# A change to a kernel

A Trainium2 kernel in raw Bass. Each change is traced through the code before it is run; then its result is given, and at the end why.

## The inputs

From the reference program:

~~~python
D_MODEL = 1024
BATCH = 1
SEQ = 256
DEPTH = 1
MLA_HEADS = 8
MLA_Q_RANK = 384
MLA_KV_RANK = 256
MLA_NOPE = 64
MLA_ROPE = 32
MLA_V = 64
MLA_SCALE = 1.0 / math.sqrt(MLA_NOPE + MLA_ROPE)
ROPE_THETA = 10000.0
FOX_HEADS = 8
FOX_DIM = 64
FOX_SCALE = 1.0 / math.sqrt(FOX_DIM)
D_FF = 2816
CONV_WIDTH = 3
BLOCK_Q = 128
EPS = 1e-6
N_ADA = 6
IN_SPLITS = (
    MLA_Q_RANK,
    MLA_KV_RANK,
    MLA_ROPE,
    FOX_HEADS * FOX_DIM,
    FOX_HEADS * FOX_DIM,
    FOX_HEADS * FOX_DIM,
    FOX_HEADS,
    D_MODEL,
    D_MODEL,
)
D_IN = sum(IN_SPLITS)
IN_OFFSETS = tuple(int(v) for v in np.cumsum(IN_SPLITS)[:-1])
D_MIX = D_MODEL
D_CONV = D_MIX // 2
D_ATTN = D_MIX - D_CONV
CONV_GROUPS = 8
HEAD_DIM = 64
V_DIM = 2 * HEAD_DIM
N_HEADS = D_ATTN // V_DIM
Q_WIDTH = N_HEADS * 2 * HEAD_DIM
D_IN_2 = 3 * D_CONV + 2 * Q_WIDTH + N_HEADS * V_DIM
Q_BLOCK = 128
N_EXPERT_GROUPS = 4
EXPERTS_PER_GROUP = 8
TOP_K = 2
D_EXPERT = D_MODEL // 2
_drawn_inputs = setup_inputs
def setup_inputs(seed=0):
    out = dict(first_inputs(seed))
    for name, value in second_inputs(seed + 1).items():
        if name != "x":
            out[name + "_2"] = value
    return out
def setup_inputs(seed=0):
    import zlib
    import numpy as np
    out = dict(_drawn_inputs(seed))
    spreads = {}
    factors = {'q_norm_g': 3.365,
     'kv_norm_g': 2.671,
     'conv_b': 3.641,
     'q_norm_g_2': 2.728,
     'k_norm_g_2': 3.502,
     'lambda_k2_2': 3.998,
     'conv_out_g_2': 11.115,
     'attn_subln_g_2': 12.358,
     'ffn_norm_g_2': 5.17}
    for name, (base, spread) in spreads.items():
        noise = np.random.default_rng([zlib.crc32(name.encode()), seed]).standard_normal(out[name].shape)
        drawn = base * np.exp(spread * noise) if base else spread * noise
        out[name] = __import__('jax').numpy.asarray(drawn.astype(out[name].dtype))
    for name, factor in factors.items():
        out[name] = (out[name] * factor).astype(out[name].dtype)
    return out
~~~

## The kernel

This version passes the check below. Parts that the changes do not touch are left out, as marked.

~~~python
import math
from contextlib import ExitStack
import numpy as np
import concourse.bass as bass
from concourse import mybir
F32 = mybir.dt.float32
F32R = mybir.dt.float32r
I32 = mybir.dt.int32
ALU = mybir.AluOpType
ACT = mybir.ActivationFunctionType
AX_X = mybir.AxisListType.X
P = 128
SEQ = 256
TT = SEQ // P
D = 1024
KD = D // P
# ... lines 17 to 19 left out
HEADS = 8
# ... lines 21 to 23 left out
ATT = HEADS * VDIM
# ... lines 25 to 30 left out
N_HEADS2, HEAD2, V2 = 4, 64, 128
LAM_INIT = 0.8 - 0.6 * math.exp(0.0)
GROUPS, EPG, D_EXP = 4, 8, 512
EXPERTS = GROUPS * EPG
CAP = 64
PER_IT = 4
TURNS = EXPERTS // PER_IT
LG = GROUPS + EXPERTS
# ... lines 39 to 42 left out
ROW = {}
_at = 0
for _name, _n in (("b_ada", 48), ("mix_g", 8), ("q_g", 3), ("kv_g", 2), ("ffn_g", 8), ("fin_g", 8),
                  ("attn_g2", 8), ("conv_w2", 12), ("conv_out_g2", 4), ("subln", 1), ("ffn_g2", 8),
                  ("qg2", 1), ("kg2", 1), ("lam", 4)):
    ROW[_name] = _at
    _at += _n
assert _at <= P
# ... lines 51 to 58 stand in the diff
    for _ in range(3):
        e = math.floor(math.log2(rest))
        q = 2.0 ** (e - 7)
        parts.append(math.floor(rest / q) * q)
        rest -= parts[-1]
    return parts + [float(np.float32(rest))]
def build(nc, t, out):
    ctx = ExitStack()
    sems = {}
    def S(name):
        if name not in sems:
            sems[name] = ctx.enter_context(nc.semaphore(name))
        return sems[name]
    def sb(name, shape, dt=F32):
        return ctx.enter_context(nc.sbuf_tensor(name, shape, dt))
    with ctx:
        ps = ctx.enter_context(nc.psum_tensor("ps", [P, 8, 512], F32))
# ... lines 76 to 83 left out
        with nc.sbuf_tensor("hL", [P, KD, SEQ], F32R) as hL:
            pass
        slot7a = sb("slot7a", [P, KD * SEQ])
        hH = sb("hH", [P, KD, SEQ], F32R)
        aH = sb("aH", [P, 12, SEQ], F32R)
        aL = sb("aL", [P, 12, SEQ], F32R)
        xT = sb("xT", [P, KD, SEQ])
# ... lines 91 to 93 left out
        colT = sb("colT", [P, 3 * P])
# ... lines 95 to 103 left out
        ident = sb("ident", [P, P])
# ... lines 105 to 114 left out
        ms = sb("ms", [P, 16])
        rstd = sb("rstd", [P, 16])
        ssq = sb("ssq", [P, 4])
# ... lines 118 to 127 left out
        slot7b = wb[:, 0:2048]
# ... lines 129 to 135 left out
        n_sq = wb[:, 0:KD * SEQ].rearrange("p (k n) -> p k n", k=KD)
# ... lines 137 to 173 left out
        wr = sb("wr", [P, KD, LG])
        lg = wa[:, 2048:2048 + TT * LG].rearrange("p (t n) -> p t n", t=TT)
# ... lines 176 to 197 left out
        hnH = aH[:, 0:8, :].rearrange("p a b -> p (a b)").rearrange("p (t d) -> p t d", t=TT)
        hnL = aL[:, 0:8, :].rearrange("p a b -> p (a b)").rearrange("p (t d) -> p t d", t=TT)
        pick = hH[:, 0:2, :]
        xg = xT
# ... lines 202 to 204 left out
        eout = wa[:, 0:1024]
        put = wa[:, 1024:1536].rearrange("p (t n) -> p t n", t=TT)
        putT = wa[:, 1536:2048].rearrange("p (r n) -> p r n", r=2)
        y_acc = wb[:, 2048:4096].rearrange("p (t d) -> p t d", t=TT)
# ... lines 209 to 299 left out
        def _(sp):
            def load_rows():
                n_rows = 0
                sp.wait_ge(S("row_steps"), 1)
                def row_dma(r, src, c0=0, n=P):
                    i, p0 = divmod(r, P)
                    k = src.shape[0]
                    sp.dma_start(rows[p0:p0 + k, i, c0:c0 + n], src).then_inc(S("rows_loaded"), 16)
# ... lines 308 to 323 left out
            for i, it in enumerate(items):
                if i == RING1:
                    load_rows()
                if i >= RING1:
                    before = items[i - RING1]
                    if before["chunks"]:
                        sp.wait_ge(S("chunk_low"), before["c1"])
                    else:
                        sp.wait_ge(S("ada_used"), before["ada"])
                for c0, n, src in it["srcs"]:
                    sp.dma_start(slot_view(it)[:, :, c0:c0 + n], src).then_inc(S(f"slot{it['slot']}_loaded"), 16)
            def expert(w, e):
                return w[e] if isinstance(e, int) else w[bass.ds(e, 1)].rearrange("e p k n -> (e p) k n")
            def load(i, src, k0, kn, width, name):
                sp.dma_start(slot(i)[:, k0 * width:(k0 + kn) * width].rearrange("p (k n) -> p k n", k=kn), src[:, k0:k0 + kn, :])\
                    .then_inc(S(name), 16)
            def load_half7(dst, e, k0):
                sp.dma_start(dst.rearrange("p (k n) -> p k n", k=4), expert(w_gate, e)[:, k0:k0 + 4, :])\
                    .then_inc(S("slot7_loaded"), 16)
            def load_gates(e, odd):
# ... lines 344 to 346 left out
                else:
                    load(6, expert(w_gate, e), 0, KD, D_EXP, "slot6_loaded")
                    load_half7(slot7a[:], e + 1, 0)
                    load_half7(slot7b, e + 1, 4)
# ... lines 351 to 357 left out
            def load_downs(e):
                for half in range(2):
                    cs = slice(512 * half, 512 * half + 512)
                    for j in range(2):
                        to = slot(4 + j)[:, 2048 * half:2048 * half + 2048].rearrange("p (k n) -> p k n", k=4)
                        sp.dma_start(to, expert(w_downx, e + j)[:, :, cs]).then_inc(S(f"downs_half{half}"), 16)
            sp.wait_ge(S("k2_turned"), 2)
            load_downs(0)
            last = {it["slot"]: it for it in items}
            for i in sorted(last, key=lambda i: last[i]["c1"]):
                sp.wait_ge(S("chunk_low"), last[i]["c1"])
                if i < 2:
# ... lines 370 to 381 stand in the diff
                    load_ups(e)
                    sp.wait_ge(S("expert_used"), pair * 4 + used)
                    load_downs(e)
                sp.wait_ge(S("expert_used"), used + 1)
                load_gates(4, 0)
                up_and_down(1, 2)
                with sp.Fori(0, TURNS - 2) as g:
# ... lines 389 to 397 left out
            sp.wait_ge(S("npass_ready"), 1)
            n = sp.value_load(npass[0:1, 0:1], min_val=1, max_val=SEQ // CAP)
            with sp.If(n > 1):
                with sp.Fori(1, n) as p:
                    used = p * (4 * EXPERTS // 2)
                    sp.wait_ge(S("expert_used"), used - 7)
                    load_gates(0, 0)
                    sp.wait_ge(S("expert_used"), used - 2)
                    load_ups(0)
                    sp.wait_ge(S("expert_used"), used)
# ... lines 408 to 410 left out
            for i in range(4):
                hf, tt = divmod(i, 2)
                sp.wait_ge(S("y_sum"), n * (8 * TURNS) + (i + 1))
                sp.dma_start(out_v[:, tt, 512 * hf:512 * hf + 512], y_acc[:, tt, 512 * hf:512 * hf + 512]).then_inc(S("stored"), 16)
            sp.wait_ge(S("stored"), 64)
        @block.gpsimd
        def _(pool):
            chain = [0]
            def link(ins):
                chain[0] += 1
                ins.then_inc(S("pool_chain"), 1)
                pool.wait_ge(S("pool_chain"), chain[0])
# ... lines 423 to 449 left out
            pool.wait_ge(S("norm_ms"), 4)
            nc.gpsimd.tensor_tensor(rstd[:, TT:2 * TT], ms[:, TT:2 * TT], minus_half[:, 0:TT], ALU.pow)\
                .then_inc(S("norm_rstd"), 1)
# ... lines 453 to 461 left out
        def _(act):
            chain = [0]
            def link(ins):
                chain[0] += 1
                ins.then_inc(S("act_chain"), 1)
                act.wait_ge(S("act_chain"), chain[0])
            def split(name, a=0, b=None):
                it = IT[name]
                for ci in range(a, len(it["chunks"]) if b is None else b):
# ... lines 471 to 476 left out
                    nc.scalar.activation(wh[:, c % CHUNKS, 0:n], src, ACT.Copy).then_inc(S("chunk_high"), 1)
# ... lines 478 to 481 left out
            with nc.allow_non_contiguous_dma("few small rows"):
                act.dma_start(pos_i[:], t["positions"].rearrange("o (t p) -> p (o t)", p=P)).then_inc(S("misc_loaded"), 16)
                act.dma_start(bf_b[:], t["b_forget"].partition_broadcast(P) if t["b_forget"].ndim == 1 else
                              t["b_forget"][0].partition_broadcast(P)).then_inc(S("misc_loaded"), 16)
                act.dma_start(wr[:, :, 0:GROUPS], t["w_router_group_2"].rearrange("(k p) n -> p k n", p=P))\
                    .then_inc(S("misc_loaded"), 16)
                act.dma_start(wr[:, :, GROUPS:LG], t["w_router_expert_2"].rearrange("(k p) n -> p k n", p=P))\
                    .then_inc(S("misc_loaded"), 16)
            def norm_square(n, k, ready):
                act.wait_ge(S("xT_ready"), ready)
                nc.scalar.activation(n_sq[:, k, :], xT[:, k, :], ACT.Square).then_inc(S("norm_sq"), 1)
            def norm_squares(n):
                for k in range(KD):
                    norm_square(n, k, XT_BASE[n] + (k + 1 if n else k // 2 + 1))
            def norm_high(n, shift, k0=0, k1=KD):
                for k in range(k0, k1):
                    act.wait_ge(S("norm_t"), IN_BASE[n] + k + 1)
# ... lines 499 to 507 left out
            nc.scalar.activation(trig[:, 4], trig[:, 2], ACT.Sin, scale=0.5).then_inc(S("rope_steps"), 1)
# ... lines 509 to 514 left out
            for j, (c0, n) in enumerate(((0, Q_RANK), (Q_RANK, KV_RANK))):
                for tt in range(TT):
                    nc.scalar.activation(flatE[:, 4096 + 384 * (2 * j + tt):4096 + 384 * (2 * j + tt) + n],
                                         cqkv[:, tt, c0:c0 + n], ACT.Square,
                                         accum_out=ssq[:, 2 * j + tt:2 * j + tt + 1]).then_inc(S("lat_sq"), 1)
# ... lines 520 to 522 left out
            for i in range(2):
                nc.scalar.activation(fqT[:, 2 * i:2 * i + 2, :].rearrange("p a b -> p (a b)"), ps[:, IT["fq"]["acc"] + i, :],
                                     ACT.Copy, scale=FOX_SCALE).then_inc(S("fq_out"), 1)
# ... lines 526 to 528 left out
            for i in range(2):
                nc.scalar.activation(fkT[:, 2 * i:2 * i + 2, :].rearrange("p a b -> p (a b)"), ps[:, IT["fk"]["acc"] + i, :],
                                     ACT.Copy).then_inc(S("fk_out"), 1)
# ... lines 532 to 545 left out
            def uq_out(i):
                for tt in range(TT):
                    nc.scalar.activation(q_tok[:, tt, 4 * i:4 * i + 4, :].rearrange("p h n -> p (h n)"),
                                         ps[:, IT[f"uq{i}"]["acc"] + tt, 0:384], ACT.Copy).then_inc(S("uq_out"), 1)
            def ukv_out(i):
                for tt in range(TT):
# ... lines 552 to 554 left out
                    nc.scalar.activation(v_tok[:, tt, 256 * i:256 * i + 256].rearrange("p (h n) -> p h n", h=4),
                                         kv[:, :, NOPE:NOPE + VDIM], ACT.Copy).then_inc(S("ukv_out"), 1)
# ... lines 557 to 566 left out
            def gate_out(j):
# ... lines 568 to 570 left out
                for i in range(2):
                    nc.scalar.activation(sig[:, 4 * j + 2 * i:4 * j + 2 * i + 2, :].rearrange("p a b -> p (a b)"),
                                         ps[:, IT[f"g{j}"]["acc"] + i, :], ACT.Copy).then_inc(S("gate_out"), 1)
            split("g1", 0, 2)
            gate_out(0)
            for i in range(4):
                act.wait_ge(S("k_turned"), i + 1)
                nc.scalar.activation(kT[0:QK, 2 * i:2 * i + 2, :].rearrange("p a b -> p (a b)"), ps[0:QK, 6 + i % 2, :],
                                     ACT.Copy).then_inc(S("kT_out"), 1)
            def exps(a):
                act.wait_ge(S("att_max"), a + 1)
                for tt, (c0, n) in enumerate(((0, P), (P, 2 * P))):
                    v = prob_of(a)[:, c0:c0 + n]
                    nc.scalar.activation(v, v, ACT.Exp, bias=nmax[:, a % 4, tt:tt + 1],
                                         accum_out=rsum[:, a % 4, tt:tt + 1]).then_inc(S("att_exp"), 1)
            def turn_out(a):
# ... lines 587 to 589 left out
                nc.scalar.activation(pT[:, a % 2, :], ps[:, 4, 0:3 * P], ACT.Copy).then_inc(S("att_pT"), 1)
            def o_high(j):
                act.wait_ge(S("att_pv"), 2 * j + 2)
                nc.scalar.activation(aH[:, (j + 4) % 8, :], ps[:, 5 + j % 2, 0:SEQ], ACT.Copy).then_inc(S("o_high"), 1)
# ... lines 594 to 616 left out
            for m in range(KD):
# ... lines 618 to 620 left out
                nc.scalar.activation(hH[:, m, :], yF[:, m, :], ACT.Copy).then_inc(S("y_high"), 1)
# ... lines 622 to 626 left out
            def conv_first(j):
# ... lines 628 to 630 left out
                for m in range(4):
                    tile = 2 * j + m if m < 2 else FT + 2 * j + m - 2
                    nc.scalar.activation(conv[:, j % 2, m, :], ps[:, IT[f"up{j}"]["acc"] + m // 2, 256 * (m % 2):256 * (m % 2) + 256],
                                         ACT.Identity, scale=colT[:, ROW["conv_w2_ff"] + tile:ROW["conv_w2_ff"] + tile + 1],
                                         bias=colT[:, ROW["conv_b"] + tile:ROW["conv_b"] + tile + 1]).then_inc(S("conv_1"), 1)
# ... lines 636 to 639 left out
            def ff_high(j):
# ... lines 641 to 644 left out
                nc.scalar.activation(aH[:, k:k + 2, :], actF[:, j % 2], ACT.Copy).then_inc(S("ff_high"), 1)
# ... lines 646 to 673 left out
            nc.scalar.activation(sq2, q2, ACT.Square).then_inc(S("q2_sq"), 1)
# ... lines 675 to 678 left out
            nc.scalar.activation(sq2, k2, ACT.Square).then_inc(S("k2_sq"), 1)
# ... lines 680 to 682 left out
            for tt in range(TT):
                nc.scalar.activation(v2[:, tt, :], ps[:, IT["v2"]["acc"] + tt, :], ACT.Copy).then_inc(S("v2_out"), 1)
# ... lines 685 to 688 left out
            for i in range(2):
                nc.scalar.activation(cz[:, 2 * i:2 * i + 2, :].rearrange("p a b -> p (a b)"), ps[:, IT["xc"]["acc"] + i, :],
                                     ACT.Copy).then_inc(S("xc_out"), 1)
            for i in range(2):
                act.wait_ge(S("k2_turned"), i + 1)
                nc.scalar.activation(kT2[:, 2 * i:2 * i + 2, :].rearrange("p a b -> p (a b)"), ps[:, 6 + i, :], ACT.Copy,
                                     scale=colT[:, ROW["kg2"]:ROW["kg2"] + 1]).then_inc(S("kT2_out"), 1)
            N2 = 2 * N_HEADS2
            def turn_out2(h):
# ... lines 698 to 700 left out
                nc.scalar.activation(pT[:, h % 2, :], ps[:, 4, 0:3 * P], ACT.Copy).then_inc(S("diff_pT"), 1)
            w2c = ROW["conv_w2"]
            def squares_o2(h):
# ... lines 704 to 706 left out
                for tt in range(TT):
                    nc.scalar.activation(squares_junk[:, tt, :], o2[:, tt, h * V2:h * V2 + V2], ACT.Square,
                                         accum_out=ssq_o[:, h, tt:tt + 1]).then_inc(S("sub_sq"), 1)
            def high_o2(h):
                act.wait_ge(S("o2_turned"), h + 1)
                nc.scalar.activation(aH[:, 4 + h, :], ps[:, 5, 256 * (h % 2):256 * (h % 2) + 256], ACT.Copy,
                                     scale=sub8[:, 0:1]).then_inc(S("mix_high"), 1)
            exps(N1)
            exps(N1 + 1)
            for st in range(N2):
# ... lines 717 to 719 left out
                elif 5 <= st < 7:
# ... lines 721 to 729 left out
                if st == 4:
                    act.wait_ge(S("cg_out"), 2)
                    for m in range(4):
                        nc.scalar.activation(cy[:, m, :], cz[:, m, :], ACT.Copy, scale=colT[:, w2c + 8 + m:w2c + 9 + m])\
# ... lines 734 to 736 left out
            squares_o2(3)
            split("w2o_attn", 3)
            high_o2(3)
            act.wait_ge(S("cy_ready"), 2)
            nc.scalar.activation(csq, cy, ACT.Square).then_inc(S("cv_sq"), 1)
            split("w2o_conv", 0, 2)
            for m in range(4):
# ... lines 744 to 758 stand in the diff
            nc.scalar.activation(ed, ed, ACT.Exp).then_inc(S("e_exp"), 1)
# ... lines 760 to 767 stand in the diff
            with act.Fori(0, n) as p:
                with act.Fori(0, TURNS) as g:
                    turn = p * TURNS + g
                    act.wait_ge(S("put_turned"), turn + 1)
                    nc.scalar.activation(putT.rearrange("p a b -> p (a b)"), ps[:, 5, :], ACT.Copy).then_inc(S("putT_out"), 1)
                    for r in range(2):
                        act.wait_ge(S("expert_used"), turn * 8 + (4 * r + 1))
                        nc.scalar.activation(sg, ps[:, 0, :], ACT.Silu).then_inc(S("e_silu"), 1)
                        act.wait_ge(S("e_turned"), turn * 2 + (r + 1))
                        nc.scalar.activation(eactT.rearrange("p a b -> p (a b)"), ps[:, 2, :], ACT.Copy).then_inc(S("e_actT"), 1)
                        for hf in range(2):
                            act.wait_ge(S("expert_used"), turn * 8 + (4 * r + 3 + hf))
                            nc.scalar.activation(eout[:, 512 * hf:512 * hf + 512], ps[:, 3 + hf, :], ACT.Copy)\
                                .then_inc(S("e_out"), 1)
                    gather_out(turn * 4 + 4)
        @block.tensor
        def _(pe):
            def mm(o_, l, r, start, stop):
                return nc.tensor.matmul(o_, l, r, start=start, stop=stop, skip_group_check=True)
            def chunk(name, ci, xh, xl, by_token, banks=None, first=True, last=True, ready=None):
# ... lines 788 to 794 left out
                for kk in range(kn):
                    k = k0 + kk
                    if ready is not None:
                        pe.wait_ge(S(ready[0]), ready[1][k])
                    st, sp_ = first and k == 0, last and k == it["kn"] - 1
                    h = wh[:, c % CHUNKS, kk * n:(kk + 1) * n]
# ... lines 801 to 813 left out
                    else:
                        for m in range(n // P):
                            cs = slice(m * P, m * P + P)
# ... lines 817 to 839 left out
            def norm_sums(n, count, bank):
                rows_n = 2 if n == 2 else 1
                for k in range(KD):
                    pe.wait_ge(S("norm_sq"), SQ_BASE[n] + k + 1)
                    ins = mm(ps[0:rows_n, bank, 0:SEQ], gain_sq[:, k, :] if n == 2 else ones[:, 0:1], n_sq[:, k, :],
                             k == 0, k == KD - 1)
                ins.then_inc(S("norm_sum"), 1)
                pe.wait_ge(S("norm_row"), count)
                for tt in range(TT):
                    c0 = SEQ + rows_n * tt
                    ins = nc.tensor.transpose(ps[:, bank, c0:c0 + rows_n], n_row[0:rows_n, tt * P:tt * P + P],
                                              ident[0:rows_n, 0:rows_n])
                ins.then_inc(S("norm_turned"), 1)
            def norm_spread(ready, count, src, bank, c0=0):
                pe.wait_ge(S(ready), count)
                for tt in range(TT):
                    ins = mm(ps[:, bank, c0 + tt * P:c0 + tt * P + P], src[:, tt:tt + 1].to_broadcast([P, P]), ident[:],
                             c0 == 0 and tt == 0, True)
                ins.then_inc(S("norm_bc"), 1)
            pe.wait_ge(S("consts"), 1)
            pe.wait_ge(S("c_loaded"), 16)
            nc.tensor.transpose(ps[:, 6, 0:KD], c_rows[:], ident[0:KD, 0:KD]).then_inc(S("c_steps"), 1)
# ... lines 862 to 937 left out
            def scores(a):
# ... lines 939 to 950 left out
                ins.then_inc(S("att_logits"), 1)
            def turn(a):
# ... lines 953 to 991 left out
            pe.wait_ge(S("o_low"), HEADS)
# ... lines 993 to 1026 left out
            pe.wait_ge(S("xT_ready"), XT_BASE[4])
# ... lines 1028 to 1044 left out
            def scores2(a):
# ... lines 1046 to 1051 left out
                ins.then_inc(S("att_logits"), 1)
# ... lines 1053 to 1101 left out
            values2(N_HEADS2 - 1)
# ... lines 1103 to 1117 left out
                chunk("w2o_attn", ci, aH[:, 4:8], aL[:, 4:8], False, 0, True, False, o_in)
            pe.wait_ge(S("cv_rstd"), 1)
            for m in range(4):
                for tt in range(TT):
                    for g in range(2):
                        c0 = 8 * tt + 2 * m + g
                        ins = mm(ps[64 * g:64 * g + 64, 6 + m // 2, 256 * (m % 2) + P * tt:256 * (m % 2) + P * tt + P],
                                 rstd[:, c0:c0 + 1].to_broadcast([P, 64]), ident[:], tt == 0 and m % 2 == 0, True)
# ... lines 1126 to 1158 stand in the diff
            mm(ps[:, 7, 32:64], ones, s0, False, False)
# ... lines 1160 to 1173 stand in the diff
                        for tt in range(TT):
                            mm(o_, hnH[:, tt, k * P:k * P + P], pick[:, tt, :], kk == 0 and tt == 0, False)
                            ins = mm(o_, hnL[:, tt, k * P:k * P + P], pick[:, tt, :], False, tt == TT - 1)
                    ins.then_inc(S("gathered"), 1)
            def gate_weights(r, j, k):
# ... lines 1179 to 1185 stand in the diff
                with pe.Fori(0, TURNS) as g:
                    turn = p * TURNS + g
                    pe.wait_ge(S("put_half"), turn * 2 + 2)
                    for r in range(2):
                        for tt in range(TT):
# ... lines 1191 to 1197 stand in the diff
                                for j in range(2):
                                    pe.wait_ge(S(f"slot{j}_loaded"), turn * 16 + (base_loaded[j] + 16))
                            elif part == 0:
# ... lines 1201 to 1206 stand in the diff
                                    cs = slice(64 * (2 * r + j), 64 * (2 * r + j) + 64)
                                    w = gate_weights(r, j, k) if part == 0 else slot(2 + j)[:, D_EXP * k:D_EXP * k + D_EXP]
                                    ins = mm(ps[64 * j:64 * j + 64, part, :], xg[:, k, cs], w, k == 0, k == KD - 1)
                            ins.then_inc(S("expert_used"), 1)
                        pe.wait_ge(S("e_act"), turn * 2 + (r + 1))
                        for f in range(4):
                            ins = nc.tensor.transpose(ps[:, 2, f * P:f * P + P], eact[:, f * P:f * P + P], ident[:])
                        ins.then_inc(S("e_turned"), 1)
                        pe.wait_ge(S("e_actT"), turn * 2 + (r + 1))
                        for hf in range(2):
                            pe.wait_ge(S(f"downs_half{hf}"), turn * 64 + (32 * r + 32))
                            for k in range(4):
                                for j in range(2):
                                    w = slot(4 + j)[:, 512 * (4 * hf + k):512 * (4 * hf + k) + 512]
                                    ins = mm(ps[64 * j:64 * j + 64, 3 + hf, :], eactT[:, k, 64 * j:64 * j + 64], w,
                                             k == 0, k == 3)
                            ins.then_inc(S("expert_used"), 1)
                        pe.wait_ge(S("putT_out"), turn + 1)
                        for i in range(4):
                            hf, tt = divmod(i, 2)
                            if tt == 0:
                                pe.wait_ge(S("e_out"), turn * 4 + (2 * r + hf + 1))
                            if r == 1 or i >= 2:
                                pe.wait_ge(S("y_sum"), turn * 8 + (4 * r + 4 + i - 1))
                            mm(ps[:, 6 + i % 2, :], putT[:, r, P * tt:P * tt + P], eout[:, 512 * hf:512 * hf + 512],
                               True, True).then_inc(S("e_put"), 1)
                    gather(turn + 1)
        @block.vector
        def _(dve):
            chain = [0]
            V = nc.vector
            def link(ins):
                chain[0] += 1
                ins.then_inc(S("dve_chain"), 1)
                dve.wait_ge(S("dve_chain"), chain[0])
# ... lines 1242 to 1251 left out
            def mean_sq(dst, src, width, sem):
                V.tensor_scalar(dst, src, 1.0 / width, EPS, ALU.mult, ALU.add).then_inc(S(sem), 1)
            def norm_mean(n, count, bank):
                rows_n = 2 if n == 2 else 1
                dve.wait_ge(S("norm_sum"), count)
                V.tensor_copy(n_row[0:rows_n, :], ps[0:rows_n, bank, 0:SEQ]).then_inc(S("norm_row"), 1)
                dve.wait_ge(S("norm_turned"), count)
                cols = ps[:, bank, SEQ:SEQ + rows_n * TT].rearrange("p (t r) -> p r t", t=TT)
                mean_sq(ms[:, 0:TT], cols[:, 0, :], D, "norm_ms")
                return cols
            def norm_apply(n, bc, scale, shift):
                def low(k):
                    dve.wait_ge(S("norm_high"), IN_BASE[n] + k + 1)
# ... lines 1265 to 1269 left out
                    ins.then_inc(S("norm_in"), 1)
# ... lines 1271 to 1284 left out
            for i in range(4):
                dve.wait_ge(S("x_turned"), i + 1)
                V.tensor_copy(xT[:, 2 * i:2 * i + 2, :].rearrange("p a b -> p (a b)"), ps[:, 1 + i, :])\
                    .then_inc(S("xT_ready"), 1)
            dve.wait_ge(S("row_steps"), 2)
            V.tensor_copy(colT[:], ps[:, 0, 0:3 * P]).then_inc(S("row_steps"), 1)
            dve.wait_ge(S("row_steps"), 3)
            dve.wait_ge(S("misc_loaded"), 64)
# ... lines 1293 to 1299 left out
            link(V.tensor_scalar(trig[:, 1], trig[:, 1], magic, None, ALU.add))
            link(V.tensor_scalar(trig[:, 1], trig[:, 1], magic, None, ALU.subtract))
            cur = trig[:, 0]
            for part in two_pi_parts():
                link(V.scalar_tensor_tensor(out=trig[:, 2], in0=trig[:, 1], scalar=-part, in1=cur, op0=ALU.mult, op1=ALU.add))
                cur = trig[:, 2]
            pi_lo = float(np.nextafter(np.float32(math.pi), np.float32(0)))
            V.tensor_scalar(trig[:, 2], trig[:, 2], pi_lo, -pi_lo, ALU.min, ALU.max).then_inc(S("rope_steps"), 1)
# ... lines 1308 to 1313 stand in the diff
            dve.wait_ge(S("rope_steps"), 3)
            link(V.tensor_tensor(trig[:, 1], trig[:, 4], trig[:, 4], ALU.mult))
            V.tensor_scalar(trig[:, 4], trig[:, 1], -2.0, 1.0, ALU.mult, ALU.add).then_inc(S("rope_steps"), 1)
            sin_t, cos_t = trig[:, 3], trig[:, 4]
            def ada_row_out(third):
                dve.wait_ge(S("ada_used"), 4 * third + 4)
                V.tensor_copy(ada_rows[third], ps[:, 7, :]).then_inc(S("ada_row"), 1)
            def ada_out(third):
# ... lines 1322 to 1324 left out
                b = colT[:, ROW["b_ada"] + 16 * third:ROW["b_ada"] + 16 * third + 16].rearrange("p (q s) -> p q s", q=4)
                link(V.tensor_tensor(dst, src, b, ALU.add))
# ... lines 1327 to 1329 left out
            V.scalar_tensor_tensor(out=scale_m[:], in0=adaT[:, SC_M:SC_M + KD], scalar=1.0,
                                   in1=colT[:, ROW["mix_g"]:ROW["mix_g"] + KD], op0=ALU.add, op1=ALU.mult)\
                .then_inc(S("ada_cols"), 1)
            dve.wait_ge(S("ada_cols"), 1)
            dve.wait_ge(S("norm_bc"), 1)
            norm_apply(0, ps[:, 4, 0:SEQ], scale_m, adaT[:, SH_M:SH_M + KD])
# ... lines 1336 to 1345 left out
            link(V.tensor_scalar(ms[:, 0:2], ssq[:, 0:2], 1.0 / Q_RANK, EPS, ALU.mult, ALU.add))
# ... lines 1347 to 1365 left out
            for j in range(5):
                dve.wait_ge(S("lat_high"), min(2 * (j // 2) + 2, 5))
                g = colT[:, ROW["q_g"] + j:ROW["q_g"] + j + 1]
                V.scalar_tensor_tensor(out=aL[:, j, :], in0=ps[:, 4 + j // 2, 256 * (j % 2):256 * (j % 2) + 256], scalar=g,
                                       in1=aH[:, j, :].bitcast(F32), op0=ALU.mult, op1=ALU.subtract).then_inc(S("lat_low"), 1)
            dve.wait_ge(S("logf_steps"), 2)
            V.tensor_tensor(fz[:, 2], fz[:, 0], fz[:, 1], ALU.subtract).then_inc(S("logf_steps"), 1)
            dve.wait_ge(S("f_cum"), 2)
            V.tensor_copy(f_tok[:].rearrange("p t h -> p (t h)"), ps[:, 6, 256:256 + TT * HEADS]).then_inc(S("f_out"), 1)
            V.tensor_scalar(nFT[:], ps[0:HEADS, 5, 0:256], -1.0, None, ALU.mult).then_inc(S("f_out"), 1)
# ... lines 1376 to 1412 left out
            def logits_in(a):
                dve.wait_ge(S("att_logits"), a + 1)
                if a == 0:
                    dve.wait_ge(S("k_turned"), 4)
                if 3 <= a < 2 * HEADS + 3:
                    dve.wait_ge(S("att_turned"), min(a - 2, 2 * HEADS))
                if a >= 2 * HEADS + 4:
                    dve.wait_ge(S("diff_turned"), (a - 4 - 2 * HEADS) // 2 + 1)
# ... lines 1421 to 1443 left out
            def o_low(j):
                dve.wait_ge(S("o_high"), j + 1)
                V.tensor_tensor(aL[:, (j + 4) % 8, :], ps[:, 5 + j % 2, 0:SEQ], aH[:, (j + 4) % 8, :].bitcast(F32),
                                ALU.subtract).then_inc(S("o_low"), 1)
# ... lines 1448 to 1461 left out
            dve.wait_ge(S("att_turned"), 2 * HEADS)
# ... lines 1463 to 1484 left out
            for i in range(2):
# ... lines 1486 to 1488 left out
                V.tensor_tensor(hL[:, 4 * i:4 * i + 4, :], yF[:, 4 * i:4 * i + 4, :], hH[:, 4 * i:4 * i + 4, :].bitcast(F32),
                                ALU.subtract).then_inc(S("y_low"), 1)
            split("wo1")
            def residual(m, src, scale, sem):
# ... lines 1493 to 1504 left out
            dve.wait_ge(S("norm_bc"), 2)
# ... lines 1506 to 1554 left out
            dve.wait_ge(S("norm_rstd"), 3)
# ... lines 1556 to 1559 left out
            dve.wait_ge(S("norm_rstd"), 4)
            V.tensor_tensor(r12[:], rstd[:, 0:TT], rstd[:, TT:2 * TT], ALU.mult).then_inc(S("norm_r12"), 1)
            dve.wait_ge(S("norm_bc"), 4)
            norm_apply(3, ps[:, 3, SEQ:2 * SEQ], scale_2, None)
            for k in range(KD):
                V.scalar_tensor_tensor(out=xT[:, k, :], in0=xT[:, k, :], scalar=colT[:, ROW["fin_g"] + k:ROW["fin_g"] + k + 1],
                                       in1=ps[:, 3, 0:SEQ], op0=ALU.mult, op1=ALU.mult).then_inc(S("xT_ready"), 1)
# ... lines 1567 to 1579 left out
            def tok_norm(name, src, dst, width, n, sem):
                dve.wait_ge(S(f"{name}_rstd"), 1)
                V.tensor_tensor(dst.rearrange("p t (h n) -> p (t h) n", n=width), src.rearrange("p t (h n) -> p (t h) n", n=width),
                                rstd[:, 0:n].unsqueeze(2).to_broadcast([P, n, width]), ALU.mult).then_inc(S(sem), 1)
# ... lines 1584 to 1678 left out
            o2_out(N_HEADS2 - 1)
# ... lines 1680 to 1691 left out
            mean_sq(ms[:, 0:16], ps[:, 6, 0:16], D_CONV // 8, "cv_ms")
            split("w2o_conv", 0, 2)
            dve.wait_ge(S("cv_bc"), 1)
            for m in range(4):
                V.scalar_tensor_tensor(out=cy[:, m, :], in0=cy[:, m, :],
                                       scalar=colT[:, ROW["conv_out_g2"] + m:ROW["conv_out_g2"] + m + 1],
                                       in1=ps[:, 6 + m // 2, 256 * (m % 2):256 * (m % 2) + 256],
                                       op0=ALU.mult, op1=ALU.mult).then_inc(S("mixF"), 1)
            for m in range(4):
                dve.wait_ge(S("mix_high"), N_HEADS2 + m + 1)
                V.tensor_tensor(aL[:, m, :], cy[:, m, :], aH[:, m, :].bitcast(F32), ALU.subtract).then_inc(S("mix_low"), 1)
            split("w2o_conv", 2)
            done("w2o_conv")
# ... lines 1705 to 1724 stand in the diff
            def first_max(src, top, tmp, oh, n):
                link(V.tensor_reduce(top, src, AX_X, ALU.max))
                link(V.tensor_tensor(tmp, src, wide(top, n), ALU.is_equal))
                link(V.tensor_tensor(tmp, tmp, desc[:, 0:n].unsqueeze(1).to_broadcast([P, TT, n]), ALU.mult))
                link(V.tensor_reduce(wm, tmp, AX_X, ALU.max))
                link(V.tensor_tensor(oh, tmp, wide(wm, n), ALU.is_equal))
            first_max(gl, gmax, gtmp, goh, GROUPS)
            gw = goh.unsqueeze(3).to_broadcast([P, TT, GROUPS, EPG])
            link(V.tensor_tensor(gprod, lg[:, :, GROUPS:LG].rearrange("p t (g e) -> p t g e", g=GROUPS), gw, ALU.mult))
            link(V.tensor_reduce(lsel, gprod.rearrange("p t g e -> p t e g"), AX_X, ALU.add))
            first_max(lsel, m1, etmp, oh1, EPG)
            link(V.scalar_tensor_tensor(out=l2, in0=oh1, scalar=NEG, in1=lsel, op0=ALU.mult, op1=ALU.add))
            first_max(l2, m2, etmp, oh2, EPG)
            link(V.tensor_tensor(etmp, oh1, oh2, ALU.add))
# ... lines 1739 to 1745 stand in the diff
                ins = V.tensor_tensor(posm[:, tt, 0:EXPERTS], ps[:, 7, 32 * tt:32 * tt + 32],
                                      sel[:, tt].rearrange("p g e -> p (g e)"), ALU.mult)
            link(ins)
            V.tensor_scalar(posm[:, :, EXPERTS:EXPERTS + PER_IT], posm[:, :, 0:PER_IT], float(CAP), None, ALU.subtract)
            link(V.tensor_reduce(npass_f[0:1, 0:1], ps[0:1, 7, 64:96], AX_X, ALU.max))
            def pick_tokens(e0, turn):
                for tt in range(TT):
                    V.tensor_tensor(pick[:, tt, :].rearrange("p (e s) -> p e s", e=PER_IT),
                                    slot_no[:].unsqueeze(1).to_broadcast([P, PER_IT, CAP]),
                                    posm[:, tt, bass.ds(e0, PER_IT)].unsqueeze(2).to_broadcast([P, PER_IT, CAP]), ALU.is_equal)\
                        .then_inc(S("pick_half"), 1)
                dve.wait_ge(S("pick_half"), turn * 2 + 2)
            def weigh_tokens(e0):
                for tt in range(TT):
                    V.tensor_tensor(put[:, tt, :].rearrange("p (e s) -> p e s", e=PER_IT),
                                    pick[:, tt, :].bitcast(F32).rearrange("p (e s) -> p e s", e=PER_IT),
# ... lines 1762 to 1767 stand in the diff
            dve.wait_ge(S("g_exp"), 1)
            link(V.tensor_reduce(gsum, gexp, AX_X, ALU.add))
            link(V.reciprocal(ggate, gsum))
            dve.wait_ge(S("e_exp"), 1)
            link(V.tensor_scalar(w1, ed, 1.0, None, ALU.add))
            link(V.reciprocal(w1, w1))
            link(V.tensor_tensor(w2, ed, w1, ALU.mult))
            link(V.tensor_tensor(oh1, oh1, wide(w1, EPG), ALU.mult))
            link(V.tensor_tensor(oh2, oh2, wide(w2, EPG), ALU.mult))
            link(V.tensor_tensor(oh1, oh1, oh2, ALU.add))
            link(V.tensor_tensor(oh1, oh1, wide(ggate, EPG), ALU.mult))
            for tt in range(TT):
                ins = V.tensor_tensor(comb[:, tt, 0:EXPERTS].rearrange("p (g e) -> p g e", g=GROUPS),
                                      oh1[:, tt].unsqueeze(1).to_broadcast([P, GROUPS, EPG]),
                                      goh[:, tt].unsqueeze(2).to_broadcast([P, GROUPS, EPG]), ALU.mult)
# ... lines 1783 to 1785 left out
            dve.wait_ge(S("y_sum"), 4)
            dve.wait_ge(S("npass_ready"), 1)
            n = dve.value_load(npass[0:1, 0:1], min_val=1, max_val=SEQ // CAP)
            with dve.Fori(0, n) as p:
                with dve.Fori(0, TURNS) as g:
                    turn = p * TURNS + g
                    for r in range(2):
                        dve.wait_ge(S("e_silu"), turn * 2 + (r + 1))
                        dve.wait_ge(S("expert_used"), turn * 8 + (4 * r + 2))
                        V.tensor_tensor(eact, sg, ps[:, 1, :], ALU.mult).then_inc(S("e_act"), 1)
                        if r == 0:
                            dve.wait_ge(S("gathered"), turn * 4 + 4)
                            dve.wait_ge(S("put_half"), turn * 2 + 2)
                            pick_tokens((g + 1) * PER_IT, turn + 1)
                            dve.wait_ge(S("put_turned"), turn + 1)
                            weigh_tokens((g + 1) * PER_IT)
                        for i in range(4):
                            hf, tt = divmod(i, 2)
                            v = y_acc[:, tt, 512 * hf:512 * hf + 512]
                            dve.wait_ge(S("e_put"), turn * 8 + (4 * r + i + 1))
                            dve.wait_ge(S("y_sum"), turn * 8 + (4 * r + i + 1))
                            V.tensor_tensor(v, v, ps[:, 6 + i % 2, :], ALU.add).then_inc(S("y_sum"), 1)
                V.tensor_scalar(slot_no[:], slot_no[:], float(CAP), None, ALU.add).then_inc(S("slot_next"), 1)
# ... lines 1809 to 1833 left out
~~~

## The check

Each version is built for the chip and then run in the instruction-level simulator with its race detector on. The run must end, and the outputs must be finite and agree with the reference within bounds. A version can fail by a data race, a semaphore race, a deadlock, NaN or inf, wrong values, a read of memory that it has not written, or a refusal by the build. The simulator fills memory that was never written with NaN and refuses most reads of bytes that still belong to an earlier tile.

## Change 1, to the kernel above

~~~diff
--- before.py
+++ after.py
@@ -51,8 +51,8 @@
 ROW["conv_w0"], ROW["conv_w1"], ROW["conv_w2_ff"], ROW["conv_b"] = P, P + 2 * FT, 2 * P, 2 * P + 2 * FT
 ROWS_TOTAL = 16 * (12 + 3 + 4 + 4)
 XT_BASE = {0: 0, 1: 4, 2: 4 + KD, 4: 4 + 3 * KD}
-SQ_BASE = {0: 0, 1: KD, 2: 2 * KD, 4: 3 * KD}
-IN_BASE = {0: 0, 1: KD, 3: 2 * KD, 4: 3 * KD}
+SQ_BASE = {0: 0, 1: KD, 2: 2 * KD}
+IN_BASE = {0: 0, 1: KD, 3: 2 * KD}
 SH_M, SC_M, G_M, SH_F, SC_F, G_F = (i * KD for i in range(6))
 def two_pi_parts():
     parts, rest = [], 2 * math.pi
@@ -370,12 +370,12 @@
                     load(i, expert(w_gate, i), 0, KD, D_EXP, f"slot{i}_loaded")
                 else:
                     load_up(0, 0)
+            sp.wait_ge(S("att_logits"), 2 * HEADS + 2 * N_HEADS2)
+            load_half7(slot7b, 3, 4)
             sp.wait_ge(S("chunk_used"), n_chunk)
             load_up(1, 1)
             load(6, expert(w_gate, 2), 0, KD, D_EXP, "slot6_loaded")
             load_half7(slot7a[:], 3, 0)
-            sp.wait_ge(S("hn_turned"), 4)
-            load_half7(slot7b, 3, 4)
             def rest_of_pass(used):
                 def up_and_down(pair, e):
                     sp.wait_ge(S("expert_used"), pair * 4 + (used - 2))
@@ -744,15 +744,18 @@
                 act.wait_ge(S("mixF"), m + 1)
                 nc.scalar.activation(aH[:, m, :], cy[:, m, :], ACT.Copy).then_inc(S("mix_high"), 1)
             split("w2o_conv", 2)
-            norm_squares(4)
             for i in range(4):
                 act.wait_ge(S("res_turned"), i + 1)
+                nc.scalar.activation(eout[:, 512 * (i % 2):512 * (i % 2) + 512], ps[:, i, :], ACT.Square,
+                                     accum_out=ssq[:, i:i + 1]).then_inc(S("row_sq"), 1)
+            for i in range(4):
                 nc.scalar.activation(y_acc[:, i // 2, 512 * (i % 2):512 * (i % 2) + 512], ps[:, i, :], ACT.Copy)\
                     .then_inc(S("y_sum"), 1)
+            act.wait_ge(S("norm_rstd"), 5)
             for i in range(4):
-                act.wait_ge(S("hn_turned"), i + 1)
-                nc.scalar.activation(hnH[:, i // 2, 512 * (i % 2):512 * (i % 2) + 512], ps[:, 4 + i % 2, :], ACT.Copy)\
-                    .then_inc(S("hn_high"), 1)
+                hf, tt = divmod(i, 2)
+                nc.scalar.activation(hnH[:, tt, 512 * hf:512 * hf + 512], ps[:, 2 * tt + hf, :], ACT.Copy,
+                                     scale=rstd[:, tt:tt + 1]).then_inc(S("hn_high"), 1)
             act.wait_ge(S("g_shift"), 1)
             nc.scalar.activation(gexp, gtmp, ACT.Exp).then_inc(S("g_exp"), 1)
             act.wait_ge(S("e_shift"), 1)
@@ -760,8 +763,11 @@
             def gather_out(count):
                 for i in range(4):
                     act.wait_ge(S("gathered"), count + (i + 1))
-                    nc.scalar.activation(xg[:, 2 * i:2 * i + 2, :].rearrange("p a b -> p (a b)"), ps[:, 6 + i % 2, :], ACT.Copy)\
-                        .then_inc(S("xg_out"), 1)
+                    for kk in range(2):
+                        g2 = ROW["ffn_g2"] + 2 * i + kk
+                        ins = nc.scalar.activation(xg[:, 2 * i + kk, :], ps[:, 6 + i % 2, SEQ * kk:SEQ * kk + SEQ], ACT.Copy,
+                                                   scale=colT[:, g2:g2 + 1])
+                    ins.then_inc(S("xg_out"), 1)
             gather_out(0)
             act.wait_ge(S("npass_ready"), 1)
             n = act.value_load(npass[0:1, 0:1], min_val=1, max_val=SEQ // CAP)
@@ -1126,33 +1132,19 @@
             ins.then_inc(S("cv_bc"), 1)
             chunk("w2o_attn", 3, aH[:, 4:8], aL[:, 4:8], False, 0, True, False, o_in)
             linear("w2o_conv", aH, aL, False, 0, False, True, ("mix_low", [5, 6, 7, 8]))
-            norm_sums(4, 4, 4)
             for i in range(4):
                 for j in range(4):
                     k = 4 * (i % 2) + j
+                    if i < 2:
+                        pe.wait_ge(S("xT_ready"), XT_BASE[4] + k + 1)
                     ins = nc.tensor.transpose(ps[:, i, j * P:j * P + P], xT[:, k, (i // 2) * P:(i // 2) * P + P], ident[:])
                 ins.then_inc(S("res_turned"), 1)
-            norm_spread("norm_rstd", 5, rstd, 5)
-            pe.wait_ge(S("misc_loaded"), 64)
-            def turn_tokens(i):
-                if i >= 2:
-                    pe.wait_ge(S("hn_low"), i - 1)
-                for j in range(4):
-                    k = 4 * (i % 2) + j
-                    ins = nc.tensor.transpose(ps[:, 4 + i % 2, j * P:j * P + P], n_sq[:, k, (i // 2) * P:(i // 2) * P + P], ident[:])
-                ins.then_inc(S("hn_turned"), 1)
+            pe.wait_ge(S("router_scaled"), 1)
             for k in range(KD):
-                pe.wait_ge(S("norm_in"), IN_BASE[4] + k + 1)
                 for tt in range(TT):
-                    ins = mm(ps[:, 6, tt * 64:tt * 64 + LG], n_sq[:, k, tt * P:tt * P + P], wr[:, k, :],
+                    ins = mm(ps[:, 6, tt * 64:tt * 64 + LG], xT[:, k, tt * P:tt * P + P], wr[:, k, :],
                              tt == 0 and k == 0, k == KD - 1)
-                if k == 4:
-                    pe.wait_ge(S("norm_in"), IN_BASE[4] + KD)
-                    turn_tokens(0)
-                    turn_tokens(1)
             ins.then_inc(S("logits"), 1)
-            turn_tokens(2)
-            turn_tokens(3)
             pe.wait_ge(S("sel"), 1)
             s0, s1 = (sel[:, tt].rearrange("p g e -> p (g e)") for tt in range(TT))
             mm(ps[:, 7, 0:32], tri, s0, True, True)
@@ -1160,14 +1152,15 @@
             mm(ps[:, 7, 32:64], tri, s1, False, True)
             mm(ps[0:1, 7, 64:96], ones[:, 0:1], s0, False, False)
             mm(ps[0:1, 7, 64:96], ones[:, 0:1], s1, False, True).then_inc(S("places"), 1)
-            pe.wait_ge(S("hn_low"), 4)
-            def gather(turn):
+            def gather(turn, first=False):
                 pe.wait_ge(S("pick_half"), turn * 2 + 2)
                 for i in range(4):
                     if i >= 2:
                         pe.wait_ge(S("xg_out"), turn * 4 + (i - 1))
-                    else:
+                    elif not first:
                         pe.wait_ge(S("y_sum"), turn * 8 + (3 + i))
+                    if first and i % 2 == 0:
+                        pe.wait_ge(S("hn_low"), i + 2)
                     for kk in range(2):
                         k = 2 * i + kk
                         o_ = ps[:, 6 + i % 2, 256 * kk:256 * kk + 256]
@@ -1179,7 +1172,7 @@
                 if r == 0 or j == 0:
                     return slot(j if r == 0 else 6)[:, D_EXP * k:D_EXP * k + D_EXP]
                 return (slot7a[:] if k < 4 else slot7b)[:, D_EXP * (k % 4):D_EXP * (k % 4) + D_EXP]
-            gather(0)
+            gather(0, first=True)
             pe.wait_ge(S("npass_ready"), 1)
             n = pe.value_load(npass[0:1, 0:1], min_val=1, max_val=SEQ // CAP)
             with pe.Fori(0, n) as p:
@@ -1191,7 +1184,6 @@
                             ins = nc.tensor.transpose(ps[:, 5, 256 * r + P * tt:256 * r + P * tt + P],
                                                       put[:, tt, P * r:P * r + P], ident[:])
                     ins.then_inc(S("put_turned"), 1)
-                    pe.wait_ge(S("xg_out"), turn * 4 + 4)
                     for r in range(2):
                         for part in range(2):
                             if part == 0 and r == 0:
@@ -1201,6 +1193,8 @@
                                 pe.wait_ge(S("slot6_loaded"), turn * 16 + 16)
                                 pe.wait_ge(S("slot7_loaded"), turn * 32 + 32)
                             for k in range(KD):
+                                if part == 0 and r == 0 and k % 2 == 0:
+                                    pe.wait_ge(S("xg_out"), turn * 4 + (k // 2 + 1))
                                 if part == 1 and k % 4 == 0:
                                     pe.wait_ge(S(f"ups_half{k // 4}"), turn * 64 + (32 * r + 32))
                                 for j in range(2):
@@ -1308,6 +1302,8 @@
             link(V.tensor_tensor(scale_2[:], colT[:, ROW["fin_g"]:ROW["fin_g"] + KD], colT[:, ROW["attn_g2"]:ROW["attn_g2"] + KD],
                                  ALU.mult))
             V.memset(gain_sq[:, :, 0], 1.0)
+            V.tensor_tensor(wr[:], wr[:], colT[:, ROW["ffn_g2"]:ROW["ffn_g2"] + KD].unsqueeze(2).to_broadcast([P, KD, LG]),
+                            ALU.mult).then_inc(S("router_scaled"), 1)
             fg = colT[:, ROW["fin_g"]:ROW["fin_g"] + KD]
             V.tensor_tensor(gain_sq[:, :, 1], fg, fg, ALU.mult)
             norm_mean(0, 1, 5)
@@ -1705,20 +1701,22 @@
             for m in range(KD):
                 V.tensor_tensor(xT[:, m, :], ps[:, m // 2, 256 * (m % 2):256 * (m % 2) + 256], xT[:, m, :], ALU.add)\
                     .then_inc(S("xT_ready"), 1)
-            norm_mean(4, 4, 4)
-            dve.wait_ge(S("norm_bc"), 5)
-            for k in range(KD):
-                V.scalar_tensor_tensor(out=n_sq[:, k, :], in0=xT[:, k, :], scalar=colT[:, ROW["ffn_g2"] + k:ROW["ffn_g2"] + k + 1],
-                                       in1=ps[:, 5, 0:SEQ], op0=ALU.mult, op1=ALU.mult).then_inc(S("norm_in"), 1)
+            dve.wait_ge(S("row_sq"), 4)
+            halves = ssq[:, 0:4].rearrange("p (t h) -> p t h", t=TT)
+            link(V.tensor_tensor(ms[:, 0:TT], halves[:, :, 0], halves[:, :, 1], ALU.add))
+            mean_sq(ms[:, 0:TT], ms[:, 0:TT], D, "norm_ms")
             def low_tokens(i):
+                hf, tt = divmod(i, 2)
+                cs = slice(512 * hf, 512 * hf + 512)
                 dve.wait_ge(S("hn_high"), i + 1)
-                V.tensor_tensor(hnL[:, i // 2, 512 * (i % 2):512 * (i % 2) + 512], ps[:, 4 + i % 2, :],
-                                hnH[:, i // 2, 512 * (i % 2):512 * (i % 2) + 512].bitcast(F32), ALU.subtract)\
-                    .then_inc(S("hn_low"), 1)
-            for i in range(2):
-                low_tokens(i)
+                dve.wait_ge(S("y_sum"), 2 * tt + hf + 1)
+                V.scalar_tensor_tensor(out=hnL[:, tt, cs], in0=y_acc[:, tt, cs], scalar=rstd[:, tt:tt + 1],
+                                       in1=hnH[:, tt, cs].bitcast(F32), op0=ALU.mult, op1=ALU.subtract).then_inc(S("hn_low"), 1)
+            dve.wait_ge(S("norm_rstd"), 5)
             dve.wait_ge(S("logits"), 1)
-            link(V.tensor_copy(lg, ps[:, 6, 0:P].rearrange("p (t n) -> p t n", t=TT)[:, :, 0:LG]))
+            for tt in range(TT):
+                ins = V.tensor_scalar(lg[:, tt, :], ps[:, 6, tt * 64:tt * 64 + LG], rstd[:, tt:tt + 1], None, ALU.mult)
+            link(ins)
             gl = lg[:, :, 0:GROUPS]
             def wide(v, n):
                 return v.unsqueeze(2).to_broadcast([P, TT, n])
@@ -1739,7 +1737,7 @@
             V.tensor_tensor(sel, etmp.unsqueeze(2).to_broadcast([P, TT, GROUPS, EPG]), gw, ALU.mult).then_inc(S("sel"), 1)
             V.tensor_tensor(ed, m2, m1, ALU.subtract).then_inc(S("e_shift"), 1)
             V.tensor_tensor(gtmp, gl, wide(gmax, GROUPS), ALU.subtract).then_inc(S("g_shift"), 1)
-            for i in range(2, 4):
+            for i in range(2):
                 low_tokens(i)
             dve.wait_ge(S("places"), 1)
             for tt in range(TT):
@@ -1762,6 +1760,8 @@
                                     comb[:, tt, bass.ds(e0, PER_IT)].unsqueeze(2).to_broadcast([P, PER_IT, CAP]), ALU.mult)\
                         .then_inc(S("put_half"), 1)
             pick_tokens(0, 0)
+            for i in range(2, 4):
+                low_tokens(i)
             link(V.tensor_scalar(npass[0:1, 1:2], npass_f[0:1, 0:1], float(CAP - 1), None, ALU.add))
             V.tensor_scalar(npass[0:1, 0:1], npass[0:1, 1:2], int(math.log2(CAP)), None, ALU.arith_shift_right)\
                 .then_inc(S("npass_ready"), 1)
~~~

### Trace

1. Inventory, in diff order.
- SQ_BASE and IN_BASE lose key 4.
- SP: `load_half7(slot7b, 3, 4)` moves ahead of `chunk_used`, behind `att_logits` 24; the `hn_turned` wait goes.
- ACT: `norm_squares(4)` goes. Squares of banks 0-3 go into `eout` with `ssq`, then `y_acc`, then `hnH` scaled by `rstd`. `gather_out` scales by `ffn_g2`.
- PE: `norm_sums(4, 4, 4)`, `norm_spread` and `turn_tokens` go. Residual transposes wait `xT_ready` per k. The router reads `xT` after `router_scaled`.
- PE gather: `first` replaces `y_sum` with `hn_low`; the `xg_out` wait is split over k.
- DVE: `wr` is multiplied by the gain; mean square comes from `ssq`; `low_tokens` reads `y_acc`; logits are scaled by `rstd`; halves 2 and 3 follow `pick_tokens`.

2. Are the deleted keys still used? The printed users of key 4 were `norm_sums(4, ...)` and the router loop's `norm_in` waits, all removed. `norm_apply` runs with n=0 and n=3 on printed lines. This closes.

3. Does the early slot7b DMA hit live bytes? `slot7b = wb[:, 0:2048]` is also `n_sq`, which norm 4 no longer writes. The SP loop before it waits on `chunk_low` for the last item of every slot, the final one being w2o_conv's. DVE issues `split("w2o_conv", 2)` after `mix_low`, which waits `mix_high`, so the convolution and o2 work has been consumed. `att_logits` 24 = 16 + 8 covers the score matmuls. Other aliases of wb are left out. `slot7_loaded` is awaited at 32, the sum of both halves, so their order is immaterial.

4. Waits that left with `norm_sums(4, 4, 4)`: it waited for eight `norm_sq`, each behind an `xT_ready`. PE therefore reached the residual transposes only after DVE had finished all eight residual adds. Now only `pe.wait_ge(S("xT_ready"), XT_BASE[4] + k + 1)` stands there. XT_BASE[4] = 4 + 24 = 28. DVE's loop is `V.tensor_tensor(xT[:, m, :], ps[:, m // 2, 256 * (m % 2):...], xT[:, m, :], ALU.add)`.

5. First trip, i=0, j=0, k=0: the wait is 29, met when m=0 completes. The transpose writes `ps[:, 0, 0:128]`. DVE's next instruction is m=1, which reads `ps[:, 0, 256:512]`, all 128 partitions of the same bank 0. Does anything order that read against the transpose? `done("w2o_conv")` comes before all the adds. The wait for 30 comes only at j=1, after the j=0 transpose was issued. Nothing orders the two.
The bytes are disjoint, but the Trainium skill's PSUM page says a TensorE write and a VectorE read in one bank and quadrant collide even at disjoint columns, and that guarding must be by bank and quadrant. The m=1 add streams 256 columns starting just as m=0 signals, so overlap is likely.

6. Remaining trips. i=0, j=1 (k=1, value 30) writes columns 128:256 with both bank-0 adds finished. j=2 (31) and j=3 (32) write bank 0 while DVE is on banks 1 and 2. i=1, j=0 (k=4, value 33) writes bank 1, whose adds m=2 and m=3 are done. i=1, j=3 waits 36, all adds. i=2 and i=3 need nothing more. The bank overlap is confined to the first transpose.

7. ACT squares: `res_turned` 1 implies `xT_ready` 32, when DVE may be on bank 2 while ACT reads bank 0; `res_turned` 2 implies 36. Later transposes write other banks. `eout` is wa[:, 0:1024]; earlier work was drained by the completed DVE chain, though wa's other aliases are left out. Overwriting `eout` at i=2 is a write after write on one engine that no printed wait orders, though nobody reads the junk.

8. Statistics: bank i holds token tile i//2 and half i%2, so `"p (t h) -> p t h"` gives the right halves. `link` orders the sum before the in-place `mean_sq`. The pool lines for `norm_rstd` 5 are left out; norm 4 still supplies exactly one `norm_ms` increment, as before. PE readers of the old `rstd` finished before `cv_bc`, which DVE had awaited.

9. Tokens: `hnH[:, tt, 512*hf]` takes `ps[:, 2 * tt + hf, :]`, matching. `low_tokens` waits `hn_high` i+1 and `y_sum` 2*tt+hf+1: for i=0..3 that is 1, 3, 2, 4, matching `y_acc` order. Gather i=0,1 covers features 0:512 and waits `hn_low` 2; i=2,3 waits 4. DVE issues halves 2 and 3 before anything that waits for gather, so there is no cycle.

10. Gather banks on the first call: bank 6 was read by the logits scaling, bank 7 by posm and npass_f, whose `link` calls precede `pick_tokens(0, 0)`; `pick_half` 2 orders both. In the loop, k=0,2,4,6 wait `xg_out` 4*turn+1..4, so the `e_put` writes to banks 6 and 7 still follow all copies out. In `gather_out` only kk=1 increments, and ACT is strict FIFO.

11. Router: `wr` is scaled after `misc_loaded` 64 and `row_steps` 3. PE waits `router_scaled` 1 and has `xT_ready` 36. rstd factors out of the product, and the DVE scaling follows `norm_rstd` 5 and `logits`. Values stay right. ACT overwrites `xg` = `xT` only after `gathered`, later in PE order than the router. Scale operands are [P, 1] fp32, legal on both engines; nothing new puts GpSimd in PSUM.

12. Weighing: semaphore counts and values close on the printed lines. One place in PSUM stays open: the k=0 transpose into bank 0 beside the m=1 read of bank 0, exposed by removing the norm sums. The forecast is a PSUM bank conflict reported as a data race. The doubt is that the bytes are disjoint, which a byte-wise detector would let pass.

Verdict before the run: it fails with a data race (chance of passing: 38 in 100).

### Result

The version failed with a data race.

~~~text
PsumBankConflict: PSUM bank conflict (core 0): PE WRITE(ps) and the earlier DVE READ(ps) both use PSUM bank 0, partitions 0-31, and nothing orders them: the earlier instruction is DVE instruction #658 and engine PE is only synchronized with DVE instructions through #657.
Prior Instruction I-7432 : DVE TensorTensor out=[dt.float32@xT_set+256:[[2048, 128], [1, 256]]] in=[dt.float32@ps_set+256:[[4096, 128], [1, 256]], dt.float32@xT_set+256:[[2048, 128], [1, 256]]] op=AluOpType.add  update:S[xT_ready]++1
Current Instruction I-5910 :  PE Matmult wait:S[xT_ready]>=29 out=[dt.float32@ps_set:[[4096, 128], [1, 128]]] in=[dt.float32@ident_set:[[128, 128], [1, 128]], dt.float32@xT_set:[[2048, 128], [1, 128]]] start_tensor_calc=True stop_tensor_calc=True is_transpose=True tile_size=(128, 128) tile_position=(0, 0) 
~~~

## Why change 1 failed

Another version passed the same check. Against the failing version:

~~~diff
--- before.py
+++ after.py
@@ -746,7 +746,7 @@
             split("w2o_conv", 2)
             for i in range(4):
                 act.wait_ge(S("res_turned"), i + 1)
-                nc.scalar.activation(eout[:, 512 * (i % 2):512 * (i % 2) + 512], ps[:, i, :], ACT.Square,
+                nc.scalar.activation(hnH[:, i // 2, 512 * (i % 2):512 * (i % 2) + 512], ps[:, i, :], ACT.Square,
                                      accum_out=ssq[:, i:i + 1]).then_inc(S("row_sq"), 1)
             for i in range(4):
                 nc.scalar.activation(y_acc[:, i // 2, 512 * (i % 2):512 * (i % 2) + 512], ps[:, i, :], ACT.Copy)\
@@ -1136,7 +1136,7 @@
                 for j in range(4):
                     k = 4 * (i % 2) + j
                     if i < 2:
-                        pe.wait_ge(S("xT_ready"), XT_BASE[4] + k + 1)
+                        pe.wait_ge(S("xT_ready"), XT_BASE[4] + max(k + 1, 2))
                     ins = nc.tensor.transpose(ps[:, i, j * P:j * P + P], xT[:, k, (i // 2) * P:(i // 2) * P + P], ident[:])
                 ins.then_inc(S("res_turned"), 1)
             pe.wait_ge(S("router_scaled"), 1)
~~~

PE's first residual transpose waits `pe.wait_ge(S("xT_ready"), XT_BASE[4] + k + 1)`: with `XT_BASE[4]` = 28 and k = 0 that is 29, met when DVE's m = 0 add completes. It writes `ps[:, 0, 0:128]`. DVE's next add, m = 1, reads `ps[:, 0, 256:512]`: bank `m // 2` is 0 for both m = 0 and m = 1. The message shows this pair: a Matmult waiting for `xT_ready` >= 29, and DVE instruction #658 reading `ps_set+256`, with PE synchronized only through #657.

In the earlier passing kernel `norm_sums(4, 4, 4)` stood before the transposes. Its eight `norm_sq` waits each followed an `xT_ready`, so all residual adds had finished. The change removed that cover and counted single residual adds, each reading 256 columns of a bank, where the hazard unit is the bank and quadrant and each bank has two such readers.

The repair's `max(k + 1, 2)` raises the first wait to 30, after both bank 0 readers. That is a cure. The other hunk moves the junk output of the squares and does not touch this pair.

The deciding rule is on the PSUM skill page, and the message agrees: two engines must not be in the same bank and quadrant at once, even at disjoint columns. On a chip an overlap raises `PSUM_COLLISION` and can give wrong data, so the hazard is real there too. A chip run is not run.

The trace in hindsight. The forecast was right, for the reported cause. Step 5 decided it: the wait for 29 is met after m = 0 while m = 1 still reads bank 0. Step 4 rightly named the lost cover. Recounting gives 28 + 1 = 29 and 28 + 8 = 36, and step 6 rightly confines the overlap to the first transpose.

The result settles step 12's doubt: disjoint bytes do not excuse the pair. Step 3 rests on left-out lines for the item order and the aliases of `wb`, step 7 for those of `wa`, step 8 for Pool's `norm_rstd`. No second fault was forecast.

To carry over. When a removed block carried the only wait for all readers of a PSUM bank, check that each new finer-grained wait counts every pending reader of that whole bank, and not only the producer of the tile consumed.
